# A change to a kernel

A Trainium2 kernel in Tile for eight cores. Each change is traced through the code before it is run; then its result is given, and at the end why.

## The inputs

From the reference program:

~~~python
D_MODEL = 2048
BATCH = 1
SEQ = 256
DEPTH = 2
CHUNK = 64
N_MIXERS = 2
HEAD_DIM = 64
N_HEADS = D_MODEL // HEAD_DIM
N_KV_HEADS = N_HEADS // 8
GROUP = N_HEADS // N_KV_HEADS
WINDOW = 128
WINDOW_CHUNKS = WINDOW // CHUNK
QKV_DIM = (N_HEADS + 2 * N_KV_HEADS) * HEAD_DIM
ROPE_THETA = 10000.0
LRU_WIDTH = D_MODEL
GATE_BLOCKS = 8
GATE_BLOCK_W = LRU_WIDTH // GATE_BLOCKS
CONV_WIDTH = 4
LRU_C = 8.0
D_FF = 4 * D_MODEL
NORM_EPS = 1e-6
NEG_INF = -1e30
kernel_name = "hybrid_swa_sink_rglru_sqrelu_trunk"
_drawn_inputs = setup_float32
def setup_float32(seed: int = 0) -> dict:
    key = jax.random.key(0)
    ks = iter(jax.random.split(key, 32))
    n_a = (DEPTH + N_MIXERS - 1) // N_MIXERS
    n_b = DEPTH // N_MIXERS
    f32 = jnp.float32
    def nrm(shape, fan_in):
        return jax.random.normal(next(ks), shape, f32) * (fan_in ** -0.5)
    def small(shape, s=0.01):
        return jax.random.normal(next(ks), shape, f32) * s
    x = jax.random.normal(next(ks), (BATCH, SEQ, D_MODEL), f32)
    mix_norm = 1.0 + small((DEPTH, D_MODEL), 0.05)
    mlp_norm = 1.0 + small((DEPTH, D_MODEL), 0.05)
    final_norm = 1.0 + small((D_MODEL,), 0.05)
    a_w_qkv = nrm((n_a, D_MODEL, QKV_DIM), D_MODEL)
    a_b_qkv = small((n_a, QKV_DIM))
    a_sinks = jax.random.normal(next(ks), (n_a, N_HEADS), f32) * 0.5
    a_w_o = nrm((n_a, N_HEADS * HEAD_DIM, D_MODEL), N_HEADS * HEAD_DIM)
    a_b_o = small((n_a, D_MODEL))
    b_w_in = nrm((n_b, D_MODEL, 2 * LRU_WIDTH), D_MODEL)
    b_b_in = small((n_b, 2 * LRU_WIDTH))
    b_conv_w = nrm((n_b, CONV_WIDTH, LRU_WIDTH), CONV_WIDTH)
    b_conv_b = small((n_b, LRU_WIDTH))
    b_gate_a_w = nrm((n_b, GATE_BLOCKS, GATE_BLOCK_W, GATE_BLOCK_W), GATE_BLOCK_W)
    b_gate_a_b = small((n_b, LRU_WIDTH))
    b_gate_x_w = nrm((n_b, GATE_BLOCKS, GATE_BLOCK_W, GATE_BLOCK_W), GATE_BLOCK_W)
    b_gate_x_b = small((n_b, LRU_WIDTH))
    u = jax.random.uniform(next(ks), (n_b, LRU_WIDTH), f32, 0.9, 0.999)
    base = u ** (1.0 / LRU_C)
    b_lambda = jnp.log(base) - jnp.log1p(-base)
    b_w_out = nrm((n_b, LRU_WIDTH, D_MODEL), LRU_WIDTH)
    b_b_out = small((n_b, D_MODEL))
    mlp_w_up = nrm((DEPTH, D_MODEL, D_FF), D_MODEL)
    mlp_w_down = nrm((DEPTH, D_FF, D_MODEL), D_FF)
    return {"x": x, "mix_norm": mix_norm, "mlp_norm": mlp_norm, "final_norm": final_norm,
            "a_w_qkv": a_w_qkv, "a_b_qkv": a_b_qkv, "a_sinks": a_sinks, "a_w_o": a_w_o, "a_b_o": a_b_o,
            "b_w_in": b_w_in, "b_b_in": b_b_in, "b_conv_w": b_conv_w, "b_conv_b": b_conv_b,
            "b_gate_a_w": b_gate_a_w, "b_gate_a_b": b_gate_a_b, "b_gate_x_w": b_gate_x_w,
            "b_gate_x_b": b_gate_x_b, "b_lambda": b_lambda, "b_w_out": b_w_out, "b_b_out": b_b_out,
            "mlp_w_up": mlp_w_up, "mlp_w_down": mlp_w_down}
def setup_float32(seed=0):
    import zlib
    import numpy as np
    out = dict(_drawn_inputs(seed))
    spreads = {}
    factors = {'a_b_qkv': 3.539,
     'a_sinks': 8.0,
     'a_b_o': 3.611,
     'b_b_in': 3.978,
     'b_conv_b': 3.937,
     'b_gate_a_b': 64.0,
     'b_gate_x_b': 29.208,
     'b_b_out': 8.0}
    for name, (base, spread) in spreads.items():
        noise = np.random.default_rng([zlib.crc32(name.encode()), seed]).standard_normal(out[name].shape)
        drawn = base * np.exp(spread * noise) if base else spread * noise
        out[name] = __import__('jax').numpy.asarray(drawn.astype(out[name].dtype))
    for name, factor in factors.items():
        out[name] = (out[name] * factor).astype(out[name].dtype)
    return out
def setup_inputs():
    return {k: jnp.asarray(v).astype(jnp.bfloat16) for k, v in setup_float32(0).items()}
~~~

## The kernel

This version passes the check below.

~~~python
import numpy as np
import ml_dtypes
import concourse.bass as bass
import concourse.tile as tile
from concourse import mybir
BF = mybir.dt.bfloat16
F32 = mybir.dt.float32
ALU = mybir.AluOpType
ACT = mybir.ActivationFunctionType
AX = mybir.AxisListType
D = 2048
RD = D ** -0.5
KT = D // 128
T = 128
DIMS8 = ("core_a", "core_b", "hbm")
def input_shard_spec():
    return {
        "mlp_norm": (None, DIMS8),
        "a_sinks": (None, DIMS8),
        "a_w_o": (None, None, DIMS8),
        "a_b_o": (None, DIMS8),
        "b_conv_w": (None, None, DIMS8),
        "b_conv_b": (None, DIMS8),
        "b_gate_a_w": (None, DIMS8, None, None),
        "b_gate_a_b": (None, DIMS8),
        "b_gate_x_w": (None, DIMS8, None, None),
        "b_gate_x_b": (None, DIMS8),
        "b_lambda": (None, DIMS8),
        "b_w_out": (None, None, DIMS8),
        "b_b_out": (None, DIMS8),
        "mlp_w_up": (None, None, DIMS8),
        "mlp_w_down": (None, DIMS8, None),
    }
def _rope_tables():
    half = 32
    freqs = 10000.0 ** (-np.arange(half, dtype=np.float32) / half)
    ang = np.arange(256, dtype=np.float32)[:, None] * freqs[None, :].astype(np.float32)
    c, s = np.cos(ang), np.sin(ang)
    return np.concatenate([c, c, -s, s], axis=1).astype(np.float32)
def kernel(tc: tile.TileContext, ins: dict, outs: list) -> None:
    nc = tc.nc
    out = outs[0]
    groups = [list(range(8))]
    pe, dve, act, pool = nc.tensor, nc.vector, nc.scalar, nc.gpsimd
    rope_dram = nc.inline_tensor(_rope_tables(), name="rope_tab")
    ident_dram = nc.inline_tensor(np.eye(128).astype(ml_dtypes.bfloat16), name="ident_bf")
    identf_dram = nc.inline_tensor(np.eye(128).astype(np.float32), name="ident_f")
    with (
        tc.sbuf_pool(name="wp", bufs=1) as wp,
        tc.sbuf_pool(name="sb", bufs=1) as sb,
        tc.sbuf_pool(name="tmp", bufs=1) as tp,
        tc.psum_pool(name="psm", bufs=5) as pm,
        tc.psum_pool(name="pss", bufs=3) as psm,
    ):
        pid_sp = nc.sync.partition_id()
        pid_gp = nc.gpsimd.partition_id()
        Ff = [[sb.tile([128, 2048], BF, name=f"F{i}_{t}") for t in range(2)] for i in range(2)]
        Fb = [[Ff[i][t][:, 0:2048].rearrange("p (r f) -> p r f", r=8) for t in range(2)] for i in range(2)]
        ssq_src = [[sb.tile([128, 1], F32, name=f"qs{i}_{t}") for t in range(2)] for i in range(6)]
        ssq_fin = [sb.tile([128, 24], F32, name=f"qf{t}") for t in range(2)]
        ssq_dst = [[sb.tile([128, 8], F32, name=f"qd{i}_{t}") for t in range(2)] for i in range(3)]
        shared = [f[:] for fl in Ff for f in fl] + [q[:] for ql in ssq_dst for q in ql] + [q[:] for q in ssq_fin]
        SYNC = mybir.DependencyInfo(mybir.DependencyClass.Sync, mybir.DependencyReason.DATA)
        chain = []
        pending = []
        def wload(out_ap, in_ap, after=None):
            d = nc.sync.dma_start(out=out_ap, in_=in_ap)
            if len(chain) >= 3:
                tc.add_manual_dep(d.ins, chain[-3].ins.name, SYNC, reason="limits the loads in flight")
            if after is not None:
                tc.add_manual_dep(d.ins, after.ins.name, SYNC, reason="lets the exchange go first")
            chain.append(d)
        def loads(n, after=None):
            for _ in range(min(n, len(pending))):
                pending.pop(0)(after)
                after = None
        xt = [sb.tile([128, D], BF, name=f"x{t}", tag=f"y{t}") for t in range(2)]
        x = ins["x"]
        g0row = sb.tile([16, 128], BF, name="g0row")
        ident = sb.tile([128, 128], BF, name="ident")
        identf = sb.tile([128, 128], F32, name="identf")
        wq = wp.tile([128, KT, 256], BF, name="wq", tag="wA")
        wkv = [wp.tile([128, KT, 64], BF, name=f"wkv{i}") for i in range(2)]
        wqv = ins["a_w_qkv"][0].rearrange("(k p) c -> p k c", p=128)
        bqkv = sb.tile([128, 384], BF, name="bqkv")
        bq = ins["a_b_qkv"]
        rope2 = sb.tile([128, 2, 128], F32, name="rope2")
        rope = [rope2[:, t, :] for t in range(2)]
        sink = sb.tile([128, 4], BF, name="sink")
        NR = 30
        prow = sb.tile([NR, 128], BF, name="prow")
        xs2 = sb.tile([128, 2, 256], BF, name="xs2")
        xs = [xs2[:, t, :] for t in range(2)]
        mask = sb.tile([128, 1024], BF, name="mask")
        pool.memset(mask[:], 0.0)
        pool.memset(mask[0:1, 0:64], 1.0)
        pool.memset(mask[32:33, 64:128], 1.0)
        pool.memset(mask[0:1, 128:640].rearrange("p (h k) -> p h k", h=4)[:, :, 64:128], -1e30)
        m192 = mask[:, 640:1024].rearrange("p (h k) -> p h k", h=2)
        pool.memset(m192[0:1, :, 128:192], -1e30)
        pool.memset(m192[32:33, :, 0:64], -1e30)
        hot = sb.tile([128, 512], BF, name="hot")
        dve.memset(hot[:], 0.0)
        ones_bf = sb.tile([128, 1], BF, name="ones_bf")
        pool.memset(ones_bf[:], 1.0)
        ones_f = sb.tile([128, 128], F32, name="ones_f")
        pool.memset(ones_f[:], 1.0)
        epsb = sb.tile([128, 1], F32, name="epsb")
        pool.memset(epsb[:], 1e-6)
        kz = [sb.tile([128, 2, 128], BF, name=f"kz{t}") for t in range(2)]
        vz = [sb.tile([128, 2, 128], BF, name=f"vz{t}") for t in range(2)]
        vhi = sb.tile([64, 2, 128], BF, name="vhi")
        for z in (*kz, *vz, vhi):
            pool.memset(z[:], 0.0)
        act.dma_start(out=ident[:], in_=ident_dram[:, :])
        act.dma_start(out=g0row[:], in_=ins["mix_norm"][0, :].rearrange("(k p) -> k p", p=128))
        act.preload_act_table_set("natural_log_exp_and_others")
        nc.sync.dma_start(out=xt[0][:], in_=x[0, 0:128, :])
        def kv_load(i):
            nc.sync.dma_start(out=wkv[i][:], in_=wqv[:, :, bass.ds((pid_sp // 2) * 64 + 2048 + 256 * i, 64)])
        for i in range(2):
            nc.sync.dma_start(out=wq[:, 8 * i:8 * i + 8, :], in_=wqv[:, 8 * i:8 * i + 8, bass.ds(pid_sp * 256, 256)])
        nc.sync.dma_start(out=bqkv[:, 0:256], in_=bq[0:1, bass.ds(pid_sp * 256, 256)].broadcast_to([128, 256]))
        nc.sync.dma_start(out=rope2[:], in_=rope_dram[:, :].rearrange("(t p) c -> p t c", p=128))
        for i in range(2):
            kv_load(i)
            nc.sync.dma_start(out=bqkv[:, 256 + 64 * i:320 + 64 * i],
                              in_=bq[0:1, bass.ds((pid_sp // 2) * 64 + 2048 + 256 * i, 64)].broadcast_to([128, 64]))
        nc.sync.dma_start(out=xt[1][:], in_=x[0, 128:256, :])
        pool.dma_start(out=sink[:], in_=ins["a_sinks"][0:1, :].broadcast_to([128, 4]))
        wo = wp.tile([128, KT, 256], BF, name="wo", tag="wo")
        def col_loads(w, view):
            for i in range(2):
                pending.append(lambda a, i=i: wload(w[:, 8 * i:8 * i + 8, :], view[:, 8 * i:8 * i + 8, :], a))
        col_loads(wo, ins["a_w_o"][0].rearrange("(k p) c -> p k c", p=128))
        def prow_load(r, ap, n=2):
            pool.dma_start(out=prow[r:r + n, :], in_=ap)
        def rows(ap):
            return ap.rearrange("(j p) -> j p", p=128)
        pool.dma_start(out=xs2[:], in_=x[0, :, bass.ds(pid_gp * 256, 256)].rearrange("(t p) c -> p t c", p=128))
        prow_load(0, ins["mix_norm"][1, bass.ds(pid_gp * 256, 256)].rearrange("(j p) -> j p", p=128))
        prow_load(2, ins["mlp_norm"].rearrange("l (j p) -> (l j) p", p=128), 4)
        prow_load(6, rows(ins["a_b_o"][0, :]))
        prow_load(8, ins["b_b_in"][0, bass.ds(pid_gp * 256, 256)].rearrange("(j p) -> j p", p=128))
        prow_load(10, ins["b_b_in"][0, bass.ds(pid_gp * 256 + 2048, 256)].rearrange("(j p) -> j p", p=128))
        prow_load(12, ins["b_conv_w"][0].rearrange("w (j p) -> (w j) p", p=128), 8)
        prow_load(20, rows(ins["b_conv_b"][0, :]))
        prow_load(26, rows(ins["b_gate_a_b"][0, :]))
        prow_load(28, rows(ins["b_gate_x_b"][0, :]))
        prow_load(22, rows(ins["b_lambda"][0, :]))
        prow_load(24, rows(ins["b_b_out"][0, :]))
        up = [[None] * 8, [None] * 8]
        dn = [[None] * 4, [None] * 4]
        def up_load(l, i, tag):
            v = ins["mlp_w_up"][l].rearrange("(k p) c -> p k c", p=128)
            b, q = i // 4, i % 4
            def go(a):
                pl = sb if tag.startswith("x") else wp
                up[l][i] = pl.tile([128, 4, 512], BF, name=f"up{l}_{i}", tag=tag)
                wload(up[l][i][:], v[:, 4 * q:4 * q + 4, 512 * b:512 * b + 512], a)
            pending.append(go)
        def dn_load(l, c, tag):
            v = ins["mlp_w_down"][l].rearrange("(m p) c -> p m c", p=128)
            def go(a, i):
                if i == 0:
                    dn[l][c] = wp.tile([128, 8, 512], BF, name=f"dn{l}_{c}", tag=tag)
                n = 8 // parts
                wload(dn[l][c][:, n * i:n * i + n, :], v[:, n * i:n * i + n, 512 * c:512 * c + 512], a)
            parts = 2 + 2 * l
            for i in range(parts):
                pending.append(lambda a, i=i: go(a, i))
        for i in range(8):
            up_load(0, i, f"up{i}")
        for c in range(4):
            dn_load(0, c, f"dn{c}")
        wiv = ins["b_w_in"][0].rearrange("(k p) c -> p k c", p=128)
        wins = {}
        def win_load(a, i, c):
            if c not in wins:
                wins[c] = wp.tile([128, KT, 256], BF, name=f"win{c}", tag=("wB", "wA")[c])
            wload(wins[c][:, 8 * i:8 * i + 8, :],
                  wiv[:, 8 * i:8 * i + 8, bass.ds(pid_sp * 256 + 2048 * c, 256)], a)
        for c in (1, 0):
            for i in range(2):
                pending.append(lambda a, i=i, c=c: win_load(a, i, c))
        gaw = wp.tile([128, 2, 256], BF, name="gaw")
        gxw = wp.tile([128, 2, 256], BF, name="gxw")
        pending.append(lambda a: wload(gaw[:], ins["b_gate_a_w"][0, 0].rearrange("(k p) c -> p k c", p=128), a))
        pending.append(lambda a: wload(gxw[:], ins["b_gate_x_w"][0, 0].rearrange("(k p) c -> p k c", p=128), a))
        wout = wp.tile([128, KT, 256], BF, name="wout")
        col_loads(wout, ins["b_w_out"][0].rearrange("(k p) c -> p k c", p=128))
        for i in range(4):
            up_load(1, i, f"up{i}")
        up_load(1, 4, "xg0")
        up_load(1, 5, "xg1")
        up_load(1, 6, "up6")
        up_load(1, 7, "up7")
        dn_load(1, 0, "wo")
        for c in range(1, 4):
            dn_load(1, c, f"dn{c - 1}")
        fgs = sb.tile([128, 256], BF, name="fgs")
        def late_loads():
            pool.dma_start(out=fgs[:], in_=ins["final_norm"][bass.ds(pid_gp * 256, 256)].unsqueeze(0).broadcast_to([128, 256]))
            pool.dma_start(out=identf[:], in_=identf_dram[:, :])
        g0 = sb.tile([128, 16], F32, name="g0")
        def const_g0():
            pg = psm.tile([128, 16], BF, name="pg", tag="s")
            pe.transpose(pg[:], g0row[:], ident[0:16, 0:16])
            dve.tensor_copy(g0[:], pg[:])
        def mmt(name):
            return pm.tile([128, 512], F32, name=name, tag="m")
        with tc.collective(replica_groups=groups, shared_outs=shared, sems=64) as cc:
            sem_i = [0]
            def send(dst, src, pattern, kind):
                s = cc.sems[sem_i[0]]
                sem_i[0] += 1
                inc = cc.remote_dma_broadcast_einops(dst, src, remote_sem=s, **{kind: pattern})
                cc.wait_inc(s, inc, acquire=[dst])
            last = [None]
            def gather_j(i, t, j, src):
                send(Fb[i][t][:, :, j * 128:(j + 1) * 128], src[:, j * 128:(j + 1) * 128], "R p f -> S p R f", "repeat")
            def gather(dst, src):
                send(dst, src[:], "R p f -> S p R f", "repeat")
            def alltoall(dst, src):
                send(dst, src, "R p S f -> S p R f", "rearrange")
            xgT = [sb.tile([128, KT, T], BF, name=f"xgT{t}", tag=f"xg{t}") for t in range(2)]
            qst = {}
            def qkv_stats(t):
                junk = tp.tile([128, D], BF, name="junk", tag="junk", bufs=1)
                ssq = tp.tile([128, 1], F32, name="ssq0", tag="ssq0")
                act.activation(junk[:], xt[t][:], ACT.Square, accum_out=ssq[:])
                lnv = tp.tile([128, 1], F32, name="lnv", tag="lnv")
                act.activation(lnv[:], ssq[:], ACT.Ln, scale=1.0 / D, bias=epsb[:])
                s1 = tp.tile([128, 1], F32, name="s1", tag="s1", bufs=2)
                act.activation(s1[:], lnv[:], ACT.Exp, scale=-0.5)
                qst[t] = s1
            def qkv_trans(t, b, half=None):
                for s in (range(2) if half is None else (half,)):
                    pt = psm.tile([128, 4, 128], BF, name="pt", tag="s")
                    k0 = b * 8 + s * 4
                    for i in range(4):
                        pe.transpose(pt[:, i, :], xt[t][:, (k0 + i) * 128:(k0 + i + 1) * 128], ident[:])
                    dve.tensor_tensor(xgT[t][:, k0:k0 + 4, :], pt[:],
                                      g0[:, k0:k0 + 4].unsqueeze(2).broadcast_to([128, 4, 128]), ALU.mult)
            def warm(n):
                pw = mmt("warm")
                for i in range(n):
                    pe.matmul(pw[:], hot[:, 0:128], hot[:], start=(i == 0), stop=(i == n - 1))
            def qkv_mm(t, which):
                for n in which:
                    p = mmt("pq")
                    w, wd = (wq, 256) if n == 0 else (wkv[n - 1], 64)
                    for k in range(KT):
                        pe.matmul(p[:, 0:wd], xgT[t][:, k, :], w[:, k, :], start=(k == 0), stop=(k == KT - 1))
                    qst[t, n] = p
            def qkv_half(t, b):
                if b == 0:
                    p = mmt("pq1")
                    for n, (c0, wd) in enumerate(((0, 256), (256, 64), (320, 64))):
                        qst[t, n] = p[:, c0:c0 + wd]
                for k in range(8 * b, 8 * b + 8):
                    for n in (1, 2, 0):
                        pe.matmul(qst[t, n], xgT[t][:, k, :], (wq if n == 0 else wkv[n - 1])[:, k, :],
                                  start=(k == 0 and n == 1), stop=(k == KT - 1 and n == 0))
            def qkv_rope(t, n):
                s1 = qst[t]
                nh, c0 = (4, 0) if n == 0 else (1, 256)
                wd = 64 * nh
                qk = tp.tile([128, wd], F32, name="qk", tag=f"qk{n}")
                dve.scalar_tensor_tensor(qk[:], qst[t, n][:, 0:wd], s1[:], bqkv[:, c0:c0 + wd], ALU.mult, ALU.add)
                v5 = qk[:].rearrange("p (h two d) -> p h two d", h=nh, two=2)
                ta = tp.tile([128, nh, 64], F32, name="ta", tag=f"ta{n}")
                tb = tp.tile([128, nh, 2, 32], F32, name="tb", tag=f"tb{n}")
                cosb = rope[t][:, 0:64].unsqueeze(1).broadcast_to([128, nh, 64])
                dve.tensor_tensor(ta[:], qk[:].rearrange("p (h d) -> p h d", h=nh), cosb, ALU.mult)
                for w in range(2):
                    sn = rope[t][:, 64 + 32 * w:96 + 32 * w].unsqueeze(1).broadcast_to([128, nh, 32])
                    dve.tensor_tensor(tb[:, :, w, :], v5[:, :, 1 - w, :], sn, ALU.mult)
                tbv = tb[:].rearrange("p h two d -> p h (two d)")
                if n == 0:
                    qb = tp.tile([128, 4, 64], BF, name="qb", tag="qb")
                    dve.tensor_tensor(qb[:], ta[:], tbv, ALU.add)
                else:
                    qb = tp.tile([128, 2, 64], BF, name="kb", tag="kb")
                    for i in range(2):
                        dve.tensor_tensor(qb[:, i:i + 1, :], ta[:], tbv, ALU.add)
                qst[t, n] = qb
            def v_head(t):
                v = tp.tile([128, 64], F32, name="vf", tag="vf")
                dve.scalar_tensor_tensor(v[:], qst[t, 2][:, 0:64], qst[t][:], bqkv[:, 320:384], ALU.mult, ALU.add)
                for i in range(2):
                    act.activation(vz[t][:, i, 64 * i:64 * i + 64], v[:], ACT.Copy)
                    if t == 0:
                        act.activation(vhi[:, i, 64 * i:64 * i + 64], v[64:128, :], ACT.Copy)
            def q_heads(t):
                ptq = psm.tile([128, 2, 128], BF, name="ptq", tag="s")
                qbf = qst[t, 0][:].rearrange("p h d -> p (h d)")
                for i in range(2):
                    pe.transpose(ptq[:, i, :], qbf[:, 128 * i:128 * i + 128], ident[:])
                qT = tp.tile([128, 2, 128], BF, name="qT", tag="qT", bufs=2)
                dve.tensor_copy(qT[:], ptq[:])
                qst[t, "qT"] = qT
            def k_head(t):
                ptk = psm.tile([128, 128], BF, name="ptk", tag="s")
                pe.transpose(ptk[:], qst[t, 1][:].rearrange("p h d -> p (h d)"), ident[:])
                for i in range(2):
                    act.activation(kz[t][64 * i:64 * i + 64, i, :], ptk[64 * i:64 * i + 64, :], ACT.Copy)
            nsink = sb.tile([128, 4], F32, name="nsink")
            def neg_sink():
                dve.tensor_scalar(nsink[:], sink[:], -1.0, None, ALU.mult)
            att = {}
            def attn_scores(t):
                qT = qst[t, "qT"]
                W = 128 if t == 0 else 192
                m4 = tp.tile([128, 4], F32, name="m4", tag="m4")
                sc = []
                for g in range(2):
                    ps = mmt(f"ps{t}{g}")
                    if t == 0:
                        pe.matmul(ps[:, 0:256], mask[:, 0:128], mask[:, 128:384], start=True, stop=False)
                        pe.matmul(ps[:, 0:256], qT[:, g, :], kz[0][:].rearrange("p a b -> p (a b)"), start=False, stop=True)
                    else:
                        pe.matmul(ps[:, 0:384], mask[:, 0:128], mask[:, 640:1024], start=True, stop=False)
                        ps2 = ps[:, 0:384].rearrange("p (i k) -> p i k", i=2)
                        pe.matmul(ps2[:, :, 0:64], qT[:, g, :], kz[0][:, :, 64:128], start=False, stop=False)
                        pe.matmul(ps2[:, :, 64:192], qT[:, g, :], kz[1][:], start=False, stop=True)
                    dve.tensor_reduce(m4[:, 2 * g:2 * g + 2], ps[:, 0:2 * W].rearrange("p (h k) -> p h k", h=2), AX.X, ALU.max)
                    sc += [ps[:, i * W:(i + 1) * W] for i in range(2)]
                nm = tp.tile([128, 4], F32, name="nm", tag="nm")
                dve.scalar_tensor_tensor(nm[:], m4[:], -0.125, nsink[:], ALU.mult, ALU.min)
                sd = tp.tile([128, 4], F32, name="sd", tag="sd")
                dve.tensor_tensor(sd[:], sink[:], nm[:], ALU.add)
                att[t] = (sc, nm, sd, W)
            def attn_exp(t):
                sc, nm, sd, W = att[t]
                es = tp.tile([128, 4], F32, name="es", tag="es")
                P = tp.tile([128, 4, W], F32, name="P", tag="junk", bufs=1)
                sm = tp.tile([128, 4], F32, name="sm", tag="sm")
                for h in range(4):
                    act.activation(P[:, h, :], sc[h], ACT.Exp, scale=0.125, bias=nm[:, h:h + 1], accum_out=sm[:, h:h + 1])
                    if h == 0:
                        act.activation(es[:], sd[:], ACT.Exp)
                Pb = tp.tile([128, 4, W], BF, name="Pb", tag="Pb", bufs=1)
                att[t] = (P, sm, es, Pb, W)
            def attn_norm(t, g):
                P, sm, es, Pb, W = att[t]
                q = slice(2 * g, 2 * g + 2)
                den = tp.tile([128, 2], F32, name="den", tag="den", bufs=2)
                dve.tensor_tensor(den[:], sm[:, q], es[:, q], ALU.add)
                dve.reciprocal(den[:], den[:])
                dve.tensor_tensor(Pb[:, q, :], P[:, q, :], den[:].unsqueeze(2).broadcast_to([128, 2, W]), ALU.mult)
            def attn_tr(t, g):
                Pb, W = att[t][3], att[t][4]
                o = W - 128
                pt = psm.tile([128, 2, 128], BF, name="ptp", tag="s")
                for i in range(2):
                    pe.transpose(pt[:, i, :], Pb[:, 2 * g + i, o:o + 128], ident[:])
                PT1 = tp.tile([128, 2, 128], BF, name="PT1", tag="PT1", bufs=2)
                dve.tensor_copy(PT1[:], pt[:])
                PT0 = None
                if t == 1:
                    PT0 = tp.tile([64, 2, 128], BF, name="PT0", tag="PT0", bufs=2)
                    pt0 = psm.tile([64, 2, 128], BF, name="ptp0", tag="s")
                    for i in range(2):
                        pe.transpose(pt0[:, i, :], Pb[:, 2 * g + i, 0:64], ident[:])
                    act.activation(PT0[:], pt0[:], ACT.Copy)
                att[t, g] = (PT1, PT0)
            def attn_pv(t, g):
                PT1, PT0 = att[t, g]
                po = mmt("po")
                if t == 1:
                    for i in range(2):
                        pe.matmul(po[:, 0:128], vhi[:, i, :], PT0[:, i, :], start=(i == 0), stop=False)
                for i in range(2):
                    pe.matmul(po[:, 0:128], vz[t][:, i, :], PT1[:, i, :], start=(t == 0 and i == 0), stop=(i == 1))
                if g == 0:
                    att[t, "ao"] = tp.tile([128, 256], BF, name="ao", tag="ao", bufs=2)
                ao = att[t, "ao"]
                last[0] = dve.tensor_copy(ao[:, g * 128:(g + 1) * 128], po[:, 0:128])
                gather_j(0, t, g, ao)
            cols = sb.tile([128, NR], F32, name="cols")
            xb = [sb.tile([128, 2, T], F32, name=f"xb{t}", tag=f"xb{t}") for t in range(2)]
            def setup_cols():
                pp = psm.tile([128, NR], BF, name="pp", tag="s")
                pe.transpose(pp[:], prow[:], ident[0:NR, 0:NR])
                dve.tensor_copy(cols[:], pp[:])
            def setup_x(t):
                px = psm.tile([128, 2, T], BF, name="px", tag="s")
                for j in range(2):
                    pe.transpose(px[:, j, :], xs[t][:, j * 128:(j + 1) * 128], ident[:])
                for j in range(2):
                    dve.tensor_scalar(xb[t][:, j, :], px[:, j, :], cols[:, 6 + j:7 + j], None, ALU.add)
                resid_gain((0, t), xb[t], 2)
            h = [[sb.tile([128, 2, T], F32, name=f"h{i}_{t}") for t in range(2)] for i in range(2)]
            fin_sem = {}
            def send_fin(t, dst, src):
                if t not in fin_sem:
                    fin_sem[t] = [cc.sems[sem_i[0]], 0, []]
                    sem_i[0] += 1
                f = fin_sem[t]
                f[1] += cc.remote_dma_broadcast_einops(dst, src, remote_sem=f[0], repeat="R p f -> S p R f")
                f[2].append(dst)
            def gather_small(dst, src):
                send(dst.unsqueeze(2), src[:], "R p f -> S p R f", "repeat")
            sqs = {}
            def square(i, t, j, ht):
                if j == 0:
                    sqs[i, t] = tp.tile([128, 2, T], BF, name="sq", tag="sq", bufs=2)
                act.activation(sqs[i, t][:, j, :], ht, ACT.Square)
            def ssq_send(i, t):
                pq = psm.tile([128, 1], F32, name="pssq", tag="s")
                for j in range(2):
                    pe.matmul(pq[:], sqs[i, t][:, j, :], ones_bf[:], start=(j == 0), stop=(j == 1))
                last[0] = act.activation(ssq_src[i][t][:], pq[:], ACT.Copy, scale=1.0 / D)
                gather_small(ssq_dst[i][t][:], ssq_src[i][t])
            def tot_col(ap, name):
                tot = tp.tile([128, 1], F32, name=name, tag=name)
                dve.tensor_reduce(tot[:], ap, AX.X, ALU.add)
                return tot
            def scale_row(i, t, pw, name):
                tot = tot_col(ssq_dst[i][t][:], "tot")
                b = tp.tile([128, 128], F32, name=name, tag=name)
                pb = psm.tile([128, 128], F32, name="pb", tag="s")
                if pw == -1.0:
                    dve.tensor_scalar(tot[:], tot[:], 1e-6, None, ALU.add)
                    dve.reciprocal(tot[:], tot[:])
                pe.matmul(pb[:], tot[:].broadcast_to([128, 128]), identf[:], start=True, stop=True)
                if pw == -1.0:
                    act.activation(b[:], pb[:], ACT.Copy)
                else:
                    act.activation(b[:], pb[:], ACT.Ln, bias=epsb[:])
                    act.activation(b[:], b[:], ACT.Exp, scale=pw)
                return b
            def scale_col(ap, pw, name):
                tot = tot_col(ap, "totc")
                b = tp.tile([128, 1], F32, name=name, tag=name)
                if pw == -1.0:
                    dve.tensor_scalar(b[:], tot[:], 1e-6, None, ALU.add)
                    dve.reciprocal(b[:], b[:])
                else:
                    act.activation(b[:], tot[:], ACT.Ln, bias=epsb[:])
                    act.activation(b[:], b[:], ACT.Exp, scale=pw)
                return b
            KORD = [2 * r + j for j in range(2) for r in range(8)]
            def feat(i, t):
                return Fb[i][t].rearrange("p r (j f) -> p (r j) f", j=2)
            rgs = {}
            def resid_gain(key, resid, gc):
                rgs[key] = tp.tile([128, 2, T], F32, name="rgain", tag=f"rgain{key[1]}")
                for j in range(2):
                    dve.tensor_scalar(rgs[key][:, j, :], resid[:, j, :], cols[:, gc + j:gc + j + 1], None, ALU.mult)
            def proj(i, t, w, resid, gc):
                hg = tp.tile([128, 256], BF, name="hg", tag="hg", bufs=2)
                sv = feat(0, t)
                for j in range(2):
                    po = psm.tile([128, T], F32, name="pproj", tag="s")
                    for n, k in enumerate(KORD):
                        pe.matmul(po[:], w[:, k, j * 128:(j + 1) * 128], sv[:, k, :], start=(n == 0), stop=(n == KT - 1))
                    last[0] = dve.scalar_tensor_tensor(hg[:, j * 128:(j + 1) * 128], po[:], cols[:, gc + j:gc + j + 1],
                                                       rgs[i, t][:, j, :], ALU.mult, ALU.add)
                    gather_j(1, t, j, hg)
                    dve.tensor_tensor(h[0][t][:, j, :], po[:], resid[:, j, :], ALU.add)
                    square(i, t, j, h[0][t][:, j, :])
            hids = {}
            def upq(l, t, b, q, hook=None, at=8):
                ps = mmt("upx")
                sv = feat(1, t)
                hooks = hook if isinstance(hook, dict) else {at: hook} if hook is not None else {}
                for n, k in enumerate(KORD):
                    if n in hooks:
                        hooks[n]()
                    for m in range(2):
                        c = 256 * q + 128 * m
                        pe.matmul(ps[:, m * 128:(m + 1) * 128], up[l][4 * b + k // 4][:, k % 4, c:c + 128], sv[:, k, :],
                                  start=(n == 0 and m == 0), stop=(n == KT - 1 and m == 1))
                def evac():
                    if (l, t) not in hids:
                        hids[l, t] = sb.tile([128, 8, T], BF, name=f"hid{l}_{t}", tag=f"hid{t}")
                    r = tp.tile([128, 256], F32, name="relu", tag="relu", bufs=2)
                    act.activation(r[:], ps[:, 0:256], ACT.Relu)
                    m0 = 4 * b + 2 * q
                    dve.tensor_tensor(hids[l, t][:, m0:m0 + 2, :], ps[:, 0:256].rearrange("p (m f) -> p m f", m=2),
                                      r[:].rearrange("p (m f) -> p m f", m=2), ALU.mult)
                return evac
            def up_half(l, t, b):
                for q in range(2):
                    upq(l, t, b, q)()
            ys = {}
            def down(t, j, p):
                if (0, t) not in ys:
                    ys[0, t] = sb.tile([128, 8, 256], BF, name=f"y0_{t}", tag=f"y{t}")
                y, hid = ys[0, t], hids[0, t]
                ps = mmt("dn")
                for mh in range(2):
                    for n in range(4):
                        c, i = 2 * p + n // 2, 2 * (n % 2) + j
                        for m in range(4 * mh, 4 * mh + 4):
                            pe.matmul(ps[:, n * 128:(n + 1) * 128], dn[0][c][:, m, i * 128:(i + 1) * 128], hid[:, m, :],
                                      start=(m == 0 and n == 0), stop=(m == 7 and n == 3))
                last[0] = act.activation(y[:, 4 * p:4 * p + 4, j * 128:(j + 1) * 128], ps[:].rearrange("p (s f) -> p s f", s=4), ACT.Copy)
                if p == 1:
                    send(Fb[0][t][:, :, j * 128:(j + 1) * 128], y[:, :, j * 128:(j + 1) * 128], "R p S f -> S p R f", "rearrange")
            CUTS = (((0, 128), (128, 128)), ((0, 128), (128, 96), (224, 32)))
            UNITS = ((0, 64), (64, 64), (128, 96), (224, 32))
            def fin_view(i, t, q):
                c0, n = CUTS[t][q]
                return Ff[i][t][:, 8 * c0:8 * (c0 + n)].rearrange("p (r f) -> p r f", r=8)
            def down_tok(t, u):
                if (1, t) not in ys:
                    ys[1, t] = sb.tile([128, 8, 256], BF, name=f"yt{t}", tag=f"y{t}")
                y, hid = ys[1, t], hids[1, t]
                o, w = UNITS[u]
                parts = [(mmt("dn"), (0, 1, 2, 3))] if u < 2 else [(mmt("dn"), (0, 1)), (mmt("dn"), (2, 3))]
                for pi, (ps, cs) in enumerate(parts):
                    for mh in range(2):
                        for c in cs:
                            for m in range(4 * mh, 4 * mh + 4):
                                wv = dn[1][c][:, m, :].rearrange("p (s f) -> p s f", s=2)[:, :, o:o + w]
                                cc0 = (c - cs[0]) * 2 * w
                                pe.matmul(ps[:, cc0:cc0 + 2 * w].rearrange("p (s f) -> p s f", s=2), hid[:, m, :], wv,
                                          start=(m == 0 and c == cs[0]), stop=(m == 7 and c == cs[-1]))
                    pv = ps[:, 0:len(cs) * 2 * w].rearrange("p (s f) -> p s f", f=w)
                    s0 = 4 * pi
                    if u < 2 or pi == 1:
                        act.activation(y[:, s0:s0 + 4, o:o + w], pv[:, 0:4, :], ACT.Copy)
                    if u < 2:
                        dve.tensor_copy(y[:, 4:8, o:o + w], pv[:, 4:8, :])
                    elif pi == 0:
                        dve.tensor_copy(y[:, 0:4, o:o + w], pv[:, 0:4, :])
                if u >= 1:
                    q = u - 1
                    c0, n = CUTS[t][q]
                    send(fin_view(0, t, q), y[:, :, c0:c0 + n], "R p S f -> S p R f", "rearrange")
            def down_wide(t, j, p):
                if (1, t) not in ys:
                    ys[1, t] = sb.tile([128, 8, 256], BF, name=f"yt{t}", tag=f"y{t}")
                y, hid = ys[1, t], hids[1, t]
                ps = mmt("dn")
                for n in range(2):
                    for m in range(8):
                        w = dn[1][2 * p + n][:, m, :].rearrange("p (s f) -> p s f", s=2)[:, :, 128 * j:128 * j + 128]
                        pe.matmul(ps[:, n * 256:(n + 1) * 256].rearrange("p (s f) -> p s f", s=2), hid[:, m, :], w,
                                  start=(m == 0 and n == 0), stop=(m == 7 and n == 1))
                pv = ps[:].rearrange("p (s f) -> p s f", s=4)
                act.activation(y[:, 4 * p:4 * p + 2, 128 * j:128 * j + 128], pv[:, 0:2, :], ACT.Copy)
                last[0] = dve.tensor_copy(y[:, 4 * p + 2:4 * p + 4, 128 * j:128 * j + 128], pv[:, 2:4, :])
                if p == 1:
                    c0, n = CUTS[t][j]
                    send(fin_view(0, t, j), y[:, :, c0:c0 + n], "R p S f -> S p R f", "rearrange")
            def reduce_setup(t):
                s2b = scale_row(0, t, -1.0, f"s2b{t}")
                sg = []
                rgs[3, t] = tp.tile([128, 2, T], F32, name="rgain3", tag=f"rgain{t}")
                for j in range(2):
                    sg.append(tp.tile([128, T], F32, name="s2g", tag=f"s2g{j}", bufs=2))
                    dve.tensor_scalar(sg[j][:], s2b[:], cols[:, j:j + 1], None, ALU.mult)
                    dve.tensor_scalar(rgs[3, t][:, j, :], h[0][t][:, j, :], cols[:, j:j + 1], None, ALU.mult)
                return s2b, sg
            def reduce(t, j, s2b):
                ps = psm.tile([128, T], F32, name="ysum", tag="s")
                for r in range(8):
                    pe.matmul(ps[:], ident[:], Fb[0][t][:, r, j * 128:(j + 1) * 128], start=(r == 0), stop=(r == 7))
                if j == 0:
                    rgs[1, t] = tp.tile([128, 256], BF, name="hg2", tag="hg", bufs=2)
                hg = rgs[1, t]
                tm = tp.tile([128, T], F32, name="tm", tag="tm", bufs=2)
                dve.tensor_tensor(tm[:], ps[:], s2b[1][j][:], ALU.mult)
                last[0] = dve.tensor_tensor(hg[:, j * 128:(j + 1) * 128], tm[:], rgs[3, t][:, j, :], ALU.add)
                gather_j(1, t, j, hg)
                dve.tensor_tensor(tm[:], ps[:], s2b[0][:], ALU.mult)
                dve.tensor_tensor(h[1][t][:, j, :], tm[:], h[0][t][:, j, :], ALU.add)
                square(1, t, j, h[1][t][:, j, :])
            def add_bout(t):
                for j in range(2):
                    dve.tensor_scalar(h[1][t][:, j, :], h[1][t][:, j, :], cols[:, 24 + j:25 + j], None, ALU.add)
                resid_gain((2, t), h[1][t], 4)
            htok = {}
            def htok_stage(t):
                pt = psm.tile([128, 2, 128], F32, name="pht", tag="s")
                for j in range(2):
                    pe.transpose(pt[:, j, :], h[0][t][:, j, :], identf[:])
                htok[t] = sb.tile([128, 2, 128], F32, name=f"htok{t}", tag=f"xb{t}")
                act.activation(htok[t][:], pt[:], ACT.Copy)
            def fin_sum(t, q, s2):
                c0, n = CUTS[t][q]
                ps = psm.tile([128, 192], F32, name="ysum", tag="s")
                pv = fin_view(0, t, q)
                for r in range(8):
                    pe.matmul(ps[:, 0:n], ident[:], pv[:, r, :], start=(r == 0), stop=(r == 7))
                hn = tp.tile([128, 192], F32, name="hn", tag="hn", bufs=2)
                dve.scalar_tensor_tensor(hn[:, 0:n], ps[:, 0:n], s2[:], htok[t][:].rearrange("p a b -> p (a b)")[:, c0:c0 + n], ALU.mult, ALU.add)
                hb = tp.tile([128, n], BF, name="hb", tag=f"hb{q}", bufs=2)
                dve.tensor_tensor(hb[:], hn[:, 0:n], fgs[:, c0:c0 + n], ALU.mult)
                send_fin(t, Fb[1][t][:, :, c0:c0 + n], hb[:])
                sq = tp.tile([128, 192], F32, name="sqf", tag="sqf")
                act.activation(sq[:, 0:n], hn[:, 0:n], ACT.Square, scale=RD, accum_out=ssq_src[3 + q][t][:])
                send_fin(t, ssq_fin[t][:, 8 * q:8 * q + 8].unsqueeze(2), ssq_src[3 + q][t][:])
            def fin_out(t):
                cc.wait_inc(fin_sem[t][0], fin_sem[t][1], acquire=fin_sem[t][2])
                sc = scale_col(ssq_fin[t][:, 0:8 * len(CUTS[t])], -0.5, "scf")
                ot = sb.tile([128, 8, 256], BF, name=f"ot{t}", tag=f"xg{t}")
                for b in range(4):
                    dst = ot[:, 2 * b:2 * b + 2, :]
                    dve.tensor_scalar(dst, Fb[1][t][:, 2 * b:2 * b + 2, :], sc[:], None, ALU.mult)
                    (nc.sync if b % 2 == 0 else act).dma_start(
                        out=out[0, t * 128:(t + 1) * 128, b * 512:(b + 1) * 512], in_=dst.rearrange("p r f -> p (r f)"))
            xc_in = [sb.tile([128, 3 + 256], F32, name=f"xc{j}") for j in range(2)]
            hs = [sb.tile([128, 256], F32, name=f"hs{j}") for j in range(2)]
            clam = sb.tile([128, 2], F32, name="clam")
            cbx = sb.tile([128, 2], F32, name="cbx")
            zero = sb.tile([128, 4], F32, name="zero")
            pool.memset(zero[:], 0.0)
            def rg_setup():
                for j in range(2):
                    dve.tensor_scalar(xc_in[j][:, 0:3], zero[:, 0:3], cols[:, 10 + j:11 + j], None, ALU.subtract)
                sw = tp.tile([128, 2], F32, name="sw", tag="sw")
                dve.tensor_tensor(sw[:], cols[:, 12:14], cols[:, 14:16], ALU.add)
                for w in range(2, 4):
                    dve.tensor_tensor(sw[:], sw[:], cols[:, 12 + 2 * w:14 + 2 * w], ALU.add)
                dve.tensor_tensor(sw[:], sw[:], cols[:, 10:12], ALU.mult)
                dve.tensor_tensor(cbx[:], sw[:], cols[:, 20:22], ALU.add)
                lam = cols[:, 22:24]
                nl = tp.tile([128, 2], F32, name="nl", tag="nl")
                dve.tensor_scalar(nl[:], lam, -1.0, None, ALU.mult)
                ab = tp.tile([128, 2], F32, name="ab", tag="ab")
                dve.tensor_tensor(ab[:], lam, nl[:], ALU.min)
                e = tp.tile([128, 2], F32, name="el", tag="el")
                act.activation(e[:], ab[:], ACT.Exp)
                l1 = tp.tile([128, 2], F32, name="l1", tag="l1")
                act.activation(l1[:], e[:], ACT.Ln, bias=1.0)
                mxl = tp.tile([128, 2], F32, name="mxl", tag="mxl")
                dve.tensor_scalar(mxl[:], nl[:], 0.0, None, ALU.max)
                sp = tp.tile([128, 2], F32, name="sp", tag="sp")
                dve.tensor_tensor(sp[:], mxl[:], l1[:], ALU.add)
                dve.tensor_scalar(clam[:], sp[:], -8.0, None, ALU.mult)
            rg = {}
            def win_mm(t, c, hook=None, at=8):
                win = wins[c // 2]
                c = c % 2
                sv = feat(1, t)
                ps = mmt("win")
                for n, k in enumerate(KORD):
                    if hook is not None and n == at:
                        hook()
                    pe.matmul(ps[:, 0:128], win[:, k, c * 128:(c + 1) * 128], sv[:, k, :], start=(n == 0), stop=(n == KT - 1))
                return ps[:, 0:128]
            def rg_x(t):
                o = 3 + t * T
                xc = tp.tile([128, 2, T], F32, name="xcv", tag="xcv")
                xcb = tp.tile([128, 2, T], BF, name="xcb", tag="xcb", bufs=2)
                got = []
                def srow():
                    got.append(scale_row(1, t, -0.5, f"sb{t}"))
                def conv(j, w):
                    if w == 0:
                        dve.tensor_scalar(xc[:, j, :], xc_in[j][:, o - 3:o - 3 + T], cols[:, 12 + j:13 + j], cbx[:, j:j + 1], ALU.mult, ALU.add)
                        return
                    dst = xc if w < 3 else xcb
                    dve.scalar_tensor_tensor(dst[:, j, :], xc_in[j][:, o - 3 + w:o - 3 + w + T], cols[:, 12 + 2 * w + j:13 + 2 * w + j],
                                             xc[:, j, :], ALU.mult, ALU.add)
                ps = win_mm(t, 2)
                srow()
                dve.tensor_tensor(xc_in[0][:, o:o + T], ps, got[0][:], ALU.mult)
                ps = win_mm(t, 3)
                conv(0, 0)
                dve.tensor_tensor(xc_in[1][:, o:o + T], ps, got[0][:], ALU.mult)
                for w in range(4):
                    if w > 0:
                        conv(0, w)
                    conv(1, w)
                rg[t] = (got[0], xc, xcb)
            zs = {}
            def rg_gates(t):
                xcb = rg[t][2]
                pgs = [mmt("gates") for _ in range(2)]
                for k in range(2):
                    for g, w in enumerate((gaw, gxw)):
                        for e in range(2):
                            pe.matmul(pgs[g][:, e * 128:(e + 1) * 128], w[:, k, e * 128:(e + 1) * 128], xcb[:, k, :],
                                      start=(k == 0 and e == 0), stop=(e == 1 and k == 1))
                z = []
                for g in range(2):
                    z.append(tp.tile([128, 2, T], F32, name=f"sg{g}", tag=f"sg{g}"))
                    for e in range(2):
                        dve.tensor_scalar(z[g][:, e, :], pgs[g][:, e * 128:(e + 1) * 128], cols[:, 26 + 2 * g + e:27 + 2 * g + e], -80.0, ALU.add, ALU.max)
                zs[t] = z
            def rg_y(t):
                ps = mmt("winy")
                sv = feat(1, t)
                for j in range(2):
                    for n, k in enumerate(KORD):
                        if j == 0 and n == 10:
                            rg_gates(t)
                        pe.matmul(ps[:, j * 128:(j + 1) * 128], wins[0][:, k, j * 128:(j + 1) * 128], sv[:, k, :],
                                  start=(j == 0 and n == 0), stop=(n == KT - 1 and j == 1))
                return ps
            rst = {}
            def rg_mid(t):
                sbr, _, xcb = rg[t]
                ps = rg_y(t)
                z = zs[t]
                mu = tp.tile([128, 2, T], F32, name="mu", tag="mu")
                a = tp.tile([128, 2, T], F32, name="av", tag="av")
                u = tp.tile([128, 2, T], F32, name="u", tag="u")
                yb = tp.tile([128, 2, T], F32, name="yb", tag="yb")
                yc = tp.tile([128, 2, T], F32, name="yc", tag="yc")
                e = tp.tile([128, 2, T], F32, name="y2", tag="y2")
                act.activation(z[0][:], z[0][:], ACT.Exp, scale=-1.0)
                act.activation(z[0][:], z[0][:], ACT.Ln, bias=1.0)
                act.activation(z[0][:], z[0][:], ACT.Exp, scale=-1.0)
                for j in range(2):
                    act.activation(a[:, j, :], z[0][:, j, :], ACT.Exp, scale=clam[:, j:j + 1])
                dve.tensor_tensor(yb[:], ps[:, 0:256].rearrange("p (j f) -> p j f", j=2), sbr[:].unsqueeze(1).broadcast_to([128, 2, T]), ALU.mult)
                for j in range(2):
                    dve.tensor_scalar(yb[:, j, :], yb[:, j, :], cols[:, 8 + j:9 + j], None, ALU.add)
                dve.tensor_scalar(yc[:], yb[:], -10.0, 10.0, ALU.max, ALU.min)
                dve.tensor_tensor(e[:], yc[:], yc[:], ALU.mult)
                act.activation(z[1][:], z[1][:], ACT.Exp, scale=-1.0)
                act.activation(z[1][:], z[1][:], ACT.Ln, bias=1.0)
                dve.scalar_tensor_tensor(mu[:], a[:], -1.0, a[:], ALU.mult, ALU.mult)
                dve.scalar_tensor_tensor(e[:], e[:], 1.0 / 0.044715, yc[:], ALU.add, ALU.mult)
                dve.tensor_scalar(mu[:], mu[:], 1.0, 1e-18, ALU.add, ALU.max)
                act.activation(e[:], e[:], ACT.Exp, scale=-1.5957691216057308 * 0.044715)
                act.activation(mu[:], mu[:], ACT.Ln)
                act.activation(e[:], e[:], ACT.Ln, bias=1.0)
                dve.scalar_tensor_tensor(u[:], mu[:], 0.5, z[1][:], ALU.mult, ALU.subtract)
                act.activation(u[:], u[:], ACT.Exp)
                act.activation(e[:], e[:], ACT.Exp, scale=-1.0)
                dve.tensor_tensor(u[:], u[:], xcb[:], ALU.mult)
                rst[t] = (a, u, e, yb)
            def rg_c(t):
                a, u, e, yb = rst[t]
                ho = tp.tile([128, 256], BF, name="ho", tag="ao", bufs=2)
                init = [0.0 if t == 0 else hs[j][:, T - 1:T] for j in range(2)]
                for j in range(2):
                    dve.tensor_tensor_scan(hs[j][:, t * T:(t + 1) * T], a[:, j, :], u[:, j, :], init[j], ALU.mult, ALU.add)
                    if j == 0:
                        dve.tensor_tensor(yb[:], yb[:], e[:], ALU.mult)
                    last[0] = dve.tensor_tensor(ho[:, j * T:(j + 1) * T], hs[j][:, t * T:(t + 1) * T], yb[:, j, :], ALU.mult)
                    gather_j(0, t, j, ho)
            ET = mybir.EngineType
            with tc.manual_schedule(engines={ET.PE, ET.Pool, ET.DVE, ET.Activation, ET.SP}):
                loads(4)
                qkv_stats(0)
                warm(7)
                const_g0()
                qkv_trans(0, 0)
                qkv_trans(0, 1)
                warm(1)
                qkv_mm(0, (0,))
                qkv_rope(0, 0)
                warm(3)
                qkv_mm(0, (1,))
                qkv_rope(0, 1)
                neg_sink()
                q_heads(0)
                warm(2)
                k_head(0)
                warm(1)
                attn_scores(0)
                qkv_mm(0, (2,))
                attn_exp(0)
                warm(2)
                qkv_trans(1, 0)
                v_head(0)
                warm(3)
                qkv_half(1, 0)
                attn_norm(0, 0)
                attn_norm(0, 1)
                attn_tr(0, 0)
                warm(2)
                attn_tr(0, 1)
                attn_pv(0, 0)
                attn_pv(0, 1)
                loads(2, last[0])
                qkv_stats(1)
                qkv_trans(1, 1)
                setup_cols()
                setup_x(0)
                warm(2)
                proj(0, 0, wo, xb[0], 2)
                loads(7, last[0])
                qkv_half(1, 1)
                ssq_send(0, 0)
                qkv_rope(1, 1)
                qkv_rope(1, 0)
                v_head(1)
                e0 = upq(0, 0, 0, 0)
                k_head(1)
                q_heads(1)
                attn_scores(1)
                setup_x(1)
                e0()
                attn_exp(1)
                e0 = upq(0, 0, 0, 1)
                for g in range(2):
                    attn_norm(1, g)
                e0()
                e0 = upq(0, 0, 1, 0, {6: lambda: attn_tr(1, 0), 8: lambda: attn_tr(1, 1), 12: lambda: attn_pv(1, 0)})
                attn_pv(1, 1)
                loads(2, last[0])
                e0()
                rg_setup()
                late_loads()
                upq(0, 0, 1, 1)()
                proj(0, 1, wo, xb[1], 2)
                loads(5, last[0])
                down(0, 0, 0)
                down(0, 1, 0)
                ssq_send(0, 1)
                s20 = reduce_setup(0)
                upq(0, 1, 0, 0)()
                down(0, 0, 1)
                loads(1, last[0])
                down(0, 1, 1)
                s21 = reduce_setup(1)
                reduce(0, 0, s20)
                loads(1, last[0])
                e0 = upq(0, 1, 0, 1, lambda: reduce(0, 1, s20), 13)
                e0()
                loads(2, last[0])
                upq(0, 1, 1, 0, lambda: ssq_send(1, 0), 13)()
                loads(8, last[0])
                rg_x(0)
                upq(0, 1, 1, 1)()
                rg_mid(0)
                down(1, 0, 0)
                down(1, 1, 0)
                rg_c(0)
                loads(1, last[0])
                down(1, 0, 1)
                add_bout(0)
                proj(2, 0, wout, h[1][0], 4)
                loads(1, last[0])
                down(1, 1, 1)
                loads(1, last[0])
                ssq_send(2, 0)
                upq(1, 0, 0, 0, lambda: reduce(1, 0, s21), 8)()
                loads(1, last[0])
                upq(1, 0, 0, 1, lambda: reduce(1, 1, s21), 6)()
                upq(1, 0, 1, 0, lambda: ssq_send(1, 1), 6)()
                loads(16, last[0])
                rg_x(1)
                upq(1, 0, 1, 1)()
                rg_mid(1)
                rg_c(1)
                htok_stage(0)
                down_wide(0, 0, 0)
                down_wide(0, 1, 0)
                add_bout(1)
                s20 = scale_col(ssq_dst[2][0][:], -1.0, "s2c0")
                down_wide(0, 0, 1)
                proj(2, 1, wout, h[1][1], 4)
                down_wide(0, 1, 1)
                ssq_send(2, 1)
                fin_sum(0, 0, s20)
                upq(1, 1, 0, 0)()
                fin_sum(0, 1, s20)
                htok_stage(1)
                upq(1, 1, 0, 1)()
                s21 = scale_col(ssq_dst[2][1][:], -1.0, "s2c1")
                up_half(1, 1, 1)
                fin_out(0)
                down_tok(1, 0)
                down_tok(1, 1)
                down_tok(1, 2)
                fin_sum(1, 0, s21)
                down_tok(1, 3)
                fin_sum(1, 1, s21)
                fin_sum(1, 2, s21)
                fin_out(1)
~~~

## The check

Each version is built for the chip and then run in the instruction-level simulator with its race detector on. The run must end, and the outputs must be finite and agree with the reference within bounds. A version can fail by a data race, a semaphore race, a deadlock, NaN or inf, wrong values, a read of memory that it has not written, or a refusal by the build. The simulator fills memory that was never written with NaN and refuses most reads of bytes that still belong to an earlier tile. Tile gives a tile its slot at its first write; tiles of one tag take their slots in the order in which the code first writes them, while other ready work may be reordered; a deadlock over slots is found when the kernel is built. The race detector takes semaphore waits and drains, with what follows from them, as order. Queue order serves between TensorE's matmuls and transposes, except in the row-tile case below; on another engine it does not order a compute instruction's write after an earlier compute instruction's read, whatever the distance. It also counts as data races, when nothing orders them, two engines on one PSUM bank and 32-partition quadrant, reads included; two matmuls from different row tiles of one tiling mode into one bank and quadrant; and two Pool instructions in which different Q7 cores both read or both write the same 16 partitions, the cores being counted from each operand's start partition. A wait on an engine's compute instruction covers its earlier compute instructions. Most reads of SBUF or PSUM bytes last written under another tensor's name are refused, padding included.

## Change 1, to the kernel above

~~~diff
--- before.py
+++ after.py
@@ -827,23 +827,21 @@
                 down(1, 0, 0)
                 down(1, 1, 0)
                 rg_c(0)
-                loads(1, last[0])
                 down(1, 0, 1)
+                down(1, 1, 1)
                 add_bout(0)
                 proj(2, 0, wout, h[1][0], 4)
-                loads(1, last[0])
-                down(1, 1, 1)
-                loads(1, last[0])
+                reduce(1, 0, s21)
+                reduce(1, 1, s21)
+                upq(1, 0, 0, 0, lambda: ssq_send(1, 1), 10)()
+                loads(99, last[0])
+                upq(1, 0, 0, 1)()
                 ssq_send(2, 0)
-                upq(1, 0, 0, 0, lambda: reduce(1, 0, s21), 8)()
-                loads(1, last[0])
-                upq(1, 0, 0, 1, lambda: reduce(1, 1, s21), 6)()
-                upq(1, 0, 1, 0, lambda: ssq_send(1, 1), 6)()
-                loads(16, last[0])
                 rg_x(1)
-                upq(1, 0, 1, 1)()
+                upq(1, 0, 1, 0)()
                 rg_mid(1)
                 rg_c(1)
+                upq(1, 0, 1, 1)()
                 htok_stage(0)
                 down_wide(0, 0, 0)
                 down_wide(0, 1, 0)
~~~

### Trace

1. The diff has one hunk, all of it in the manual schedule.
- `loads(1, last[0])` after `rg_c(0)` goes, as do the two around `down(1, 1, 1)` and the one between the `upq(1,0,0,*)` calls. `loads(16, ...)` becomes `loads(99, last[0])` after `upq(1,0,0,0)`. These touch `pending`, `chain` and tags up6, up7, wo, dn0 to dn2.
- `down(1,1,1)` moves ahead of `add_bout(0)` and `proj(2,0)`. It touches `y1`, `Fb[0][1]` and PSUM tag m.
- `reduce(1,0)` and `reduce(1,1)` leave their hooks and follow `proj(2,0)`. They touch `Fb[0][1]`, `Fb[1][1]`, tags hg, tm, sq and PSUM tag s.
- `ssq_send(1,1)` becomes a hook at 10 of `upq(1,0,0,0)`. `ssq_send(2,0)` moves after `upq(1,0,0,1)`.
- `upq(1,0,1,0)` falls after `rg_x(1)`, and `upq(1,0,1,1)` after `rg_c(1)`.

2. Is any weight used while its Python entry is still `None`? The order of `pending` is wo 1-2, up0 3-10, dn0 11-18 (two parts each), win 19-22, gaw and gxw 23-24, wout 25-26, up1_0..3 27-30, up1_4 31, up1_5 32, up1_6 33, up1_7 34, dn1 35-50 (four parts each). The calls before the hunk take 4+2+7+2+5+1+1+2+8 = 32. So `proj(2,0,wout)` has its weight, and `upq(1,0,0,*)`, which indexes `up[l][4 * b + k // 4]` with b=0, reads entries 0..3, all present. `loads(99)` takes `min(99, 18)` = 18, items 33 to 50. The first use of entries 6 and 7 is `upq(1,0,1,0)`, traced later. `dn[1]` is first used in `down_wide`, later still. Every entry exists at its use.

3. Can those 18 loads wait for slots in a cycle? up1_6 takes the slot of up0_6, last read in `upq(0,1,1,1)`. dn1_0 takes tag wo, last read in `proj(0,1)`. dn1_1..3 take dn0..dn2, whose readers are `down(t,j,p)` with c = 2p + n//2; the last, `down(1,1,1)`, is now traced before the loads. All old readers precede.
The first load also waits for `last[0]`, which after the hook is the `act.activation` of `ssq_send(1,1)`, traced before. The others wait on `chain[-3]`, an earlier load. Every edge points backward in the text, so a load can be late but not circular. `upq(1,0,1,0)` waits for items 33 and 34, the first two of the batch.

4. May `reduce(1,*)` overwrite `Fb[1][1]` on a remote core that still reads it? The readers there are the matmuls of `upq(0,1,*,*)` through `sv = feat(1, t)`. Core A's `reduce(1,0)` reads `Fb[0][1][:, r, 0:128]` for r = 0, 3, ..., 7, each under the wait of the `send` in `down(1,0,1)`. Core B issues that send after its `down` matmuls, which read `hid[:, m, :]` for m = 0..7, hence after all four `upq(0,1)` evacuations. Each evacuation follows its whole matmul group. So B's reads precede B's send, A's wait, A's ysum and then A's `gather_j(1, 1, 0, hg)`. For j=1 the chain runs through `down(1,1,1)` on the same hids. The remote overwrite is ordered without help from the removed distance.

5. `down(1,1,1)` moved earlier: does its all-to-all hit `Fb[0][1]` while `proj(0,1)` reads it on another core? A's hid(0,1) needs both halves of `Fb[1][1]` from B, and B's j=1 half is sent after `proj(0,1)`'s second group of matmuls. That covers both groups of reads. Closed.

6. `rg_c(1)` next writes `Fb[0][1]`, read by the ysum matmuls of `reduce(1,0)` and `reduce(1,1)`. A's `rg_x(1)` walks all of `KORD` over `Fb[1][1]`, so it waits for both gathers from each B. Each of B's gathers reads `hg`, computed from `tm`, computed from `ps` after its stop matmul at r=7. Both are thus finished before A's `ho` exists.

7. `Fb[0][0]` and `Fb[1][0]`: `down_wide(0,j,1)` overwrites what `proj(2,0)` read, in another layout (bytes of both halves). Its hid(1,0) needs all four `upq(1,0,*)`, the last now after `rg_c(1)` but still before `down_wide(0,0,0)`. Those read both halves of `Fb[1][0]` sent by every core's `proj(2,0)`, so the remote `proj` reads are done. `fin_sum(0)`'s writes into `Fb[1][0]` follow the all-to-all of every core, hence every core's `upq(1,0)`.

8. Tag sq has `bufs=2`. First writes run (1,0), (2,0), (1,1), (2,1). `proj(2,0)` now leaves (2,0) unsent when `reduce(1,0)` writes (1,1); both are live at once. (1,1) takes the slot of (1,0), read by `ssq_send(1,0)` in `upq(0,1,1,0)`, which is earlier. (2,1) is written in `proj(2,1)`, after both sends. Two slots suffice.
Tag hg: order hg(0,1), hg2(0), hg(2,0), hg2(1); hg2(1) reuses hg2(0), whose gathers were issued before `rg_x(0)`. Nothing later has to run for that release.

9. Is `s21` the right object at `reduce`? It is the pair from `reduce_setup(1)`; the rebinding to `scale_col` comes later. `rgs[3,1]` sits in rgain1, next replaced by `add_bout(1)`, after the reduces. `add_bout(0)` writes rgain0 and `h[1][0]` only. `s2g{j}` has two slots for two tokens' tiles. The values are unchanged.

10. PSUM tag s, three slots: po j0, po j1, ysum j0, ysum j1 (slot of po j0), pssq (slot of po j1). po j0 is freed by `dve.tensor_tensor(h[0][t]...)`, which needs nothing from the reduces. The ysum readers on DVE are traced before pssq. No reversal appears.
The hook at n=10 puts `pssq` matmuls inside the open `upx` group. Each tile owns a whole bank, and the PSUM page of the Trainium skill limits `first_mm` to the bank it writes, so the `upx` sums survive.
Tag m: two win, winy and two gates tiles in `rg_x(1)` and `rg_mid(1)` make five; the earlier `upx` tiles are evacuated at once by `()`. `upq(1,0,1,1)` waits for a win bank whose DVE reader is earlier.

11. Do the statistics reach their readers? `ssq_dst[1][1]` is sent in the hook, and `scale_row(1, 1, ...)` in `rg_x(1)` comes after. `ssq_dst[2][0]` is sent before `rg_x(1)`; `scale_col` comes after `down_wide(0,1,0)`. Each has its own source, destination and semaphore. The count of sends is unchanged, so `sem_i` stays as far below 64 as it was, and all cores number alike. A semaphore race finds no shared semaphore here.

12. Cross-core waiting: `reduce(1,0)` stalls PE until all eight cores have sent `down(1,0,1)`, and those sends depend only on earlier text. Every core runs the same order, so the text is a valid order of execution. Which engine issues the sends is not printed, but even one shared with the loads would only see backward edges.

13. Forecast: no fault found. The riskiest new access is the earlier gather of `reduce(1,*)` into remote `Fb[1][1]`; `send(Fb[0][t]..., y...)` at `if p == 1:` in `down`, fed by all eight `hid[:, m, :]`, orders it after the remote reads. The late batch of loads costs time only. The version is expected to pass.

Verdict before the run: it passes the check (chance of passing: 90 in 100).

### Result

The version passed the check.

## Why change 1 passed

A near version read memory that it had not written, or went out of bounds:

~~~text
concourse.bass_interp.WorkerFailure: Worker process crashed during simulation: 1 (exit code 1), 2 (exit code 1), 3 (exit code 1), 4 (exit code 1), 5 (exit code 1), 6 (exit code 1), 7 (exit code 1), 8 (exit code 1)
Worker 1 raised RuntimeError: Attempt to read data for sbuf tensor dn1_3_1747 (id: 215) accessed memory that's potentially conflicting with
- dn0_2_817 (line 166, id: 146)
(The other workers' errors are in this exception's `raised`, and on stderr.)
~~~

From that version to this one:

~~~diff
--- before.py
+++ after.py
@@ -835,5 +835,5 @@
                 reduce(1, 1, s21)
                 upq(1, 0, 0, 0, lambda: ssq_send(1, 1), 10)()
-                loads(16, last[0])
+                loads(99, last[0])
                 upq(1, 0, 0, 1)()
                 ssq_send(2, 0)
~~~

The weak point is the number of queued weight loads. `pending` receives 50 entries in all. The calls before the changed region take 32, which leaves 18: `up_load(1, 6, "up6")`, `up_load(1, 7, "up7")` and sixteen `dn1` parts, since `parts = 2 + 2 * l` gives four for each of four tiles.

The original kernel drained them with four `loads(1, last[0])` and `loads(16, last[0])`, 20 requests capped by `min(n, len(pending))`. Change 1 deletes those four single calls, and no later call remains, so the one that stays must take all 18. `loads(99, last[0])` does.

The near version kept `loads(16, last[0])`. It stops two entries short, so the last two parts of `dn1_3`, blocks 4 to 7 of `dn[1][3]`, are never loaded. `dn_load(1, c, f"dn{c - 1}")` places that tile on tag `dn2`, the former slot of `dn0_2`. `down_wide` reads all m = 0..7, and the message names exactly this pair: `dn1_3` against `dn0_2`.

The deciding rule, from the task's statement of the check and the message, is that most reads of bytes still belonging to an earlier tile are refused. In this version every part is written, and `down(1, 1, 1)`, the last reader of `dn0_2`, precedes the batch in the text.

On a chip. No chip run of this version is shown, and a pass in the simulator leaves that open.

The trace in hindsight. The forecast was right. Step 2 decided it, with step 3: 32 entries consumed, "18, items 33 to 50", and old readers earlier. Recounted, 50 − 32 = 18 and 2 + 16 = 18, so no part of `dn1` is missed. One detail is false: step 4 lists the partials that `reduce(1,0)` reads as r = 0, 3, ..., 7, but `for r in range(8)` reads all eight, and its conclusion, which needs the wait on every core, stands. Step 12 left open the engine that issues the sends. Step 13 named the gather into `Fb[1][1]` as the riskiest access, while the near run broke on the load count that step 2 had closed. The pass settles, for the simulator, the doubts on slots, remote overwrites and waiting in steps 3 to 8 and 12.

To carry over. When a change removes or merges calls that drain a queue of deferred loads, recount entries queued against entries taken before each reader, down to the parts of a tile. A tile that exists in Python may still have parts that no load has written.
